# A change to a kernel

A Trainium2 kernel in Tile for eight cores. Each change is traced through the code before it is run; then its result is given, and at the end why.

## The inputs

From the reference program:

~~~python
D_MODEL = 1024
BATCH = 1
SEQ = 1024
DEPTH = 1
MEM_LEN = 256
EPS = 1e-6
SB_HEADS = 16
SB_HEAD_DIM = 64
SB_WIDTH = SB_HEADS * SB_HEAD_DIM
SB_BLOCK = 128
SSD_EXPAND = 2
SSD_INNER = SSD_EXPAND * D_MODEL
SSD_HEAD_DIM = 64
SSD_HEADS = SSD_INNER // SSD_HEAD_DIM
SSD_GROUPS = 4
SSD_HEADS_PER_GROUP = SSD_HEADS // SSD_GROUPS
SSD_STATE = 128
SSD_CONV = 4
SSD_CHUNK = 128
SSD_CONV_DIM = SSD_INNER + 2 * SSD_GROUPS * SSD_STATE
MEM_HEADS = 4
MEM_HEAD_DIM = 256
MEM_WIDTH = MEM_HEADS * MEM_HEAD_DIM
N_BRANCHES = 3
D_FF = 4 * D_MODEL
IN_SIZES = (3 * SB_WIDTH, SSD_INNER, SSD_CONV_DIM, SSD_HEADS, MEM_WIDTH, N_BRANCHES * D_MODEL)
D_IN_PROJ = int(sum(IN_SIZES))
SPLIT_POINTS = tuple(int(v) for v in np.cumsum(IN_SIZES)[:-1])
kernel_name = "hybrid_gated_stickbreak_ssd_memxattn_block"
_drawn_inputs = setup_float32
def setup_float32(seed: int = 0) -> dict:
    key = jax.random.key(0)
    ks = jax.random.split(key, 24)
    nrm = jax.random.normal
    f32 = jnp.float32
    def gain(k, n):
        return 1.0 + 0.05 * nrm(k, (DEPTH, n), f32)
    dt0 = jnp.exp(jax.random.uniform(ks[6], (DEPTH, SSD_HEADS), f32, minval=np.log(1e-3), maxval=np.log(1e-1)))
    dt_bias = dt0 + jnp.log(-jnp.expm1(-dt0))
    return {
        "x": nrm(ks[0], (BATCH, SEQ, D_MODEL), f32),
        "mem": nrm(ks[1], (BATCH, MEM_LEN, D_MODEL), f32),
        "norm_mix_pre": gain(ks[2], D_MODEL),
        "w_in": nrm(ks[3], (DEPTH, D_MODEL, D_IN_PROJ), f32) * D_MODEL ** -0.5,
        "conv_w": nrm(ks[4], (DEPTH, SSD_CONV, SSD_CONV_DIM), f32) * SSD_CONV ** -0.5,
        "conv_b": 0.02 * nrm(ks[5], (DEPTH, SSD_CONV_DIM), f32),
        "dt_bias": dt_bias,
        "a_log": jnp.log(jax.random.uniform(ks[7], (DEPTH, SSD_HEADS), f32, minval=1.0, maxval=16.0)),
        "d_skip": 1.0 + 0.1 * nrm(ks[8], (DEPTH, SSD_HEADS), f32),
        "ssd_norm": gain(ks[9], SSD_INNER),
        "norm_mem": gain(ks[10], D_MODEL),
        "w_mem_kv": nrm(ks[11], (DEPTH, D_MODEL, 2 * MEM_WIDTH), f32) * D_MODEL ** -0.5,
        "w_sb_out": nrm(ks[12], (DEPTH, SB_WIDTH, D_MODEL), f32) * SB_WIDTH ** -0.5,
        "w_ssd_out": nrm(ks[13], (DEPTH, SSD_INNER, D_MODEL), f32) * SSD_INNER ** -0.5,
        "w_mem_out": nrm(ks[14], (DEPTH, MEM_WIDTH, D_MODEL), f32) * MEM_WIDTH ** -0.5,
        "w_o": nrm(ks[15], (DEPTH, D_MODEL, D_MODEL), f32) * D_MODEL ** -0.5,
        "norm_mix_post": gain(ks[16], D_MODEL),
        "norm_mlp_pre": gain(ks[17], D_MODEL),
        "w_up": nrm(ks[18], (DEPTH, D_MODEL, D_FF), f32) * D_MODEL ** -0.5,
        "w_down": nrm(ks[19], (DEPTH, D_FF, D_MODEL), f32) * D_FF ** -0.5,
        "norm_mlp_post": gain(ks[20], D_MODEL),
    }
def setup_float32(seed=0):
    import zlib
    import numpy as np
    out = dict(_drawn_inputs(seed))
    spreads = {}
    factors = {'conv_b': 16.615, 'norm_mem': 8.0, 'd_skip': 7.632, 'ssd_norm': 8.0}
    for name, (base, spread) in spreads.items():
        noise = np.random.default_rng([zlib.crc32(name.encode()), seed]).standard_normal(out[name].shape)
        drawn = base * np.exp(spread * noise) if base else spread * noise
        out[name] = __import__('jax').numpy.asarray(drawn.astype(out[name].dtype))
    for name, factor in factors.items():
        out[name] = (out[name] * factor).astype(out[name].dtype)
    return out
def setup_inputs():
    return {k: jnp.asarray(v).astype(jnp.bfloat16) for k, v in setup_float32(0).items()}
~~~

## The kernel

This version passes the check below. Parts that the changes do not touch are left out, as marked.

~~~python
import contextlib
import concourse.bass as bass
from concourse import mybir
from concourse.replica_groups import get_cc_xor_peer_info
BF = mybir.dt.bfloat16
F32 = mybir.dt.float32
AF = mybir.ActivationFunctionType
OP = mybir.AluOpType
AX = mybir.AxisListType
EPS = 1e-6
ALL = [list(range(8))]
def input_shard_spec():
    return {}
def kernel(tc, ins, outs):
# ... lines 15 to 26 left out
    gid = pid // 2
    par = pid % 2
    V, S, G, T = nc.vector, nc.scalar, nc.gpsimd, nc.tensor
    def mm(o, lhsT, rhs, start, stop):
        return T.matmul(o, lhsT, rhs, start=start, stop=stop, skip_group_check=True)
    with tc.sbuf_pool(name="cst", bufs=1) as cst, tc.sbuf_pool(name="act", bufs=1) as act, tc.sbuf_pool(name="tmp", bufs=2) as tmp, \
# ... lines 33 to 35 left out
        def bank(dt=F32, pool=None):
            if pool is None:
                if mode[0] == 2:
                    mode[1] += 1
                    pool = pzp if mode[1] % 7 % 2 else psp
                else:
                    pool = (psp, pzp)[mode[0]]
            return pool.tile([128, 512] if dt == F32 else [128, 1024], dt, tag="b", name="b" + stg[0])
        mode = [2, 0]
        stg = ["0"]
        s2tag = dict(mem0="A", pr="A", mem1="B", prT="B", qT="C", cbm="C", mgb="C", kT="D", kTb="N", bt="D", mgT="D", h1b="E",
                     ysb="F", u2="F", carry0="G", bcm="E", sbr="G", carry1="H", fo="H", carry2="L", carry3="M", ymT="I", qa="J", qr="K")
        def s2(name, shape=(128, 1024), dt=BF):
            return act.tile(list(shape), dt, name=name, tag=s2tag[name])
        def wslot(cols, name):
            return wbig.tile([128, 8, cols], BF, name=name, tag="w")
        def wload(w, c0, cols, off, src=None):
# ... lines 53 to 68 left out
        wv = wslot(388, "wvdz")
        wload(wv, 0, 128, 2048 + pid * 128)
        wload(wv, 128, 4, 8192 + pid * 4)
        wx = wslot(384, "wx")
        wload(wx, 256, 128, 7168 + gid * 128 + par * 512)
        crow = cst.tile([15, 128], BF, name="crow")
# ... lines 75 to 79 left out
        wq, wk, wmq = wqk[:, :, 0:128], wqk[:, :, 128:256], wqk[:, :, 256:384]
        dtb = cst.tile([128, 4], BF, name="dtb")
        nc.sync.dma_start(out=dtb[:], in_=ins["dt_bias"][0, bass.ds(pid * 4, 4)].partition_broadcast(128))
        alg = cst.tile([128, 4], BF, name="alg")
        nc.sync.dma_start(out=alg[:], in_=ins["a_log"][0, bass.ds(pid * 4, 4)].partition_broadcast(128))
        me = []
# ... lines 86 to 89 left out
        wkk = wslot(256, "wkk")
# ... lines 91 to 100 left out
        nc.sync.dma_start(out=xo[:], in_=x[bass.ds(pid * 128, 128), :])
        gpost = cst.tile([128, 1024], BF, name="gpost")
        gmlp = cst.tile([128, 1024], BF, name="gmlp")
        nc.sync.dma_start(out=gpost[:], in_=ins["norm_mix_post"][0].partition_broadcast(128))
        nc.sync.dma_start(out=gmlp[:], in_=ins["norm_mlp_post"][0].partition_broadcast(128))
        def a2a(dst, src):
            with tc.collective(replica_groups=ALL, shared_outs=[dst], sems=1) as cc:
                cc.remote_dma_broadcast_einops(dst, src, remote_sem=cc.sems[0], rearrange="R p S f -> S p R f")
                cc.wait_inc(cc.sems[0], 16, acquire=[dst])
        chunks = {}
        def big(key, src, shape, tag=None):
            w = act.tile(shape, BF, name="wchunk_" + tag, tag=tag) if tag else wbig.tile(shape, BF, name="wchunk", tag="w")
            nc.sync.dma_start(out=w[:], in_=src)
            chunks[key] = w
        ident = cst.tile([128, 128], BF, name="ident")
        V.memset(ident[:], 1.0)
        tri = cst.tile([128, 128], BF, name="tri")
        V.memset(tri[:], 1.0)
        tril = cst.tile([128, 128], BF, name="tril")
        V.memset(tril[:], 1.0)
        ones = cst.tile([128, 128], BF, name="ones")
        V.memset(ones[:], 1.0)
        umat = cst.tile([128, 128], BF, name="umat")
        V.memset(umat[:], 1.0)
        G.affine_select(out=ident[:], in_=ident[:], compare_op=OP.is_equal, fill=0.0, base=0,
                        pattern=[[-1, 128]], channel_multiplier=1)
        G.affine_select(out=tri[:], in_=tri[:], compare_op=OP.is_ge, fill=0.0, base=0,
                        pattern=[[1, 128]], channel_multiplier=-1)
        G.affine_select(out=tril[:], in_=tril[:], compare_op=OP.is_gt, fill=0.0, base=0,
                        pattern=[[1, 128]], channel_multiplier=-1)
        G.affine_select(out=umat[:], in_=umat[:], compare_op=OP.is_gt, fill=0.0, base=0,
                        pattern=[[-1, 128]], channel_multiplier=1)
        nones = cst.tile([128, 128], BF, name="nones")
        V.memset(nones[:], -1.0)
        ntri = cst.tile([128, 128], BF, name="ntri")
        V.tensor_scalar(ntri[:], tril[:], 1.0, None, op0=OP.subtract)
        nmask = cst.tile([128, 128], BF, name="nmask")
        V.tensor_scalar(nmask[:], tril[:], 1.0, 1e30, op0=OP.subtract, op1=OP.mult)
        nhalf = cst.tile([128, 16], F32, name="nhalf")
        V.memset(nhalf[:], -0.5)
        epsc = cst.tile([128, 1], F32, name="epsc")
        V.memset(epsc[:], EPS)
        prm = cst.tile([128, 64], F32, name="prm")
        pp = bank(BF)
        T.transpose(pp[:, 0:40], prow[:], ident[0:40, 0:40])
        V.tensor_copy(prm[:, 0:40], pp[:, 0:40])
        g_mix, g_mem, g_mlp, g_ssd = prm[:, 0:8], prm[:, 8:16], prm[:, 16:24], prm[:, 24:40]
        exps, silus = [], []
        def switch(name, before):
            pre = S.preload_act_table_set(name)
            for i in before:
                tc.add_manual_dep(pre.ins, i.ins.name, mybir.DependencyInfo(
                    mybir.DependencyClass.NoSync, mybir.DependencyReason.DATA), reason="table set")
            est.enter_context(tc.issue_after(pre.ins))
        switch("natural_log_exp_and_others", [])
        stg[0] = "nrm"
        def rstd_pool(ms, n, nm):
            r = tmp.tile([128, n], F32, name="rs_" + nm, tag="rs_" + nm)
            G.tensor_scalar(r[:], ms, EPS, None, op0=OP.add)
            G.tensor_tensor(r[:], r[:], nhalf[:, 0:n], op=OP.pow)
            return r
        def norm_T(src, dst, gain, i):
            junk = tmp.tile([128, 1024], BF, name="junk", tag="junk", bufs=1)
            ms = tmp.tile([128, 1], F32, name="ms", tag="ms")
            S.activation(junk[:], src[:], AF.Square, scale=1.0 / 32.0, accum_out=ms[:])
            r = rstd_pool(ms[:], 1, "n")
            un = tmp.tile([128, 1024], BF, name="un", tag="un")
            V.tensor_scalar(un[:], src[:], r[:], None, op0=OP.mult)
            p = bank(BF)
            for k in range(8):
                T.transpose(p[:, k * 128:(k + 1) * 128], un[:, k * 128:(k + 1) * 128], ident[:])
            V.tensor_tensor(dst, p[:].rearrange("p (k t) -> p k t", k=8),
                            gain.unsqueeze(2).to_broadcast([128, 8, 128]), op=OP.mult)
        wu = pap.tile([128, 512], F32, name="wu", tag="ya")
        for i in range(90):
            mm(wu[:, 0:128], nones[:], nones[:], True, True)
        uTh = [act.tile([128, 8, 512], BF, name=f"uT{i}", tag=f"uT{i}") for i in range(2)]
        def uTs(k, t0, nt):
            o = t0 % 4 * 128
            return uTh[t0 // 4][:, k, o:o + nt * 128]
        def in_norm(h, pool):
            xs = xh[h]
            ms = tmp.tile([128, 4], F32, name="ms4_", tag="ms4_")
            for t in range(4):
                if t % 2:
                    j_ = tmp.tile([128, 1024], BF, name="jkb", tag="un")
                    V.scalar_tensor_tensor(j_[:], xs[:, t, :], 1.0 / 1024, xs[:, t, :], op0=OP.mult, op1=OP.mult,
                                           accum_out=ms[:, t:t + 1])
                else:
                    j_ = tmp.tile([128, 1024], BF, name="jka", tag="junk", bufs=1)
                    S.activation(j_[:], xs[:, t, :], AF.Square, scale=1.0 / 32.0, accum_out=ms[:, t:t + 1])
            S.activation(ms[:], ms[:], AF.Ln, bias=epsc[:])
            S.activation(ms[:], ms[:], AF.Exp, scale=-0.5)
            for t in range(4):
                V.tensor_scalar(xs[:, t, :], xs[:, t, :], ms[:, t:t + 1], None, op0=OP.mult)
            for k2 in range(4):
                p = bank(BF, pool)
                for t in range(4):
                    for kk in range(2):
                        k = 2 * k2 + kk
                        T.transpose(p[:, kk * 512 + t * 128:kk * 512 + (t + 1) * 128], xs[:, t, k * 128:(k + 1) * 128], ident[:])
                for kk in range(2):
                    k = 2 * k2 + kk
                    if kk:
                        V.tensor_scalar(uTh[h][:, k, :], p[:, kk * 512:kk * 512 + 512], g_mix[:, k:k + 1], None, op0=OP.mult)
                    else:
                        S.activation(uTh[h][:, k, :], p[:, kk * 512:kk * 512 + 512], AF.Copy, scale=g_mix[:, k:k + 1])
        qT = s2("qT")
        kT = [s2("kT"), s2("kTb")]
        vt = act.tile([128, 2, 8, 128], BF, name="vt", tag="vt")
        for i in range(2):
# ... lines 212 to 316 stand in the diff
                cwv = prm[:, 40 + 4 * j + w:41 + 4 * j + w]
                if w == 0:
                    V.tensor_scalar(acc[:], src, cwv, None, op0=OP.mult)
                else:
# ... lines 321 to 400 stand in the diff
                    h = 2 * h2 + hh
# ... lines 402 to 452 stand in the diff
        stg[0] = "conv"
        for h in range(2):
            for j in range(2):
                hs = slice(h * 512, (h + 1) * 512)
                silus.append(S.activation(xc[:, j, hs], xcv[:, j, hs], AF.Silu, bias=prm[:, 52 + j:53 + j]))
        stg[0] = "ssd"
        mode[0] = 1
        cbm = s2("cbm", (128, 8, 128))
        for c2 in range(2):
            p = bank()
            for cc in range(4):
                c = c2 * 4 + cc
                mm(p[:, cc * 128:(cc + 1) * 128], bct[:, 0, c * 128:(c + 1) * 128],
                   bct[:, 1, c * 128:(c + 1) * 128], cc == 0, cc == 3)
            V.tensor_tensor(cbm[:, c2 * 4:c2 * 4 + 4, :], p[:].rearrange("p (a b) -> p a b", a=4),
                            tri[:].unsqueeze(1).to_broadcast([128, 4, 128]), op=OP.mult)
        dcol = cst.tile([128, 2], F32, name="dcol")
        dsv = dsk[:].rearrange("p (t i) -> p t i", t=2)
        V.tensor_copy(dcol[0:64, :], dsv[0:64, :, 0])
        V.tensor_copy(dcol[64:128, :], dsv[64:128, :, 1])
        ddg = cst.tile([128, 2, 128], BF, name="ddg")
        for i in range(2):
            V.tensor_scalar(ddg[:, i, :], ident[:], dcol[:, i:i + 1], None, op0=OP.mult)
        xdt = act.tile([128, 8, 256], BF, name="xdt", tag="xdt")
        xe = act.tile([128, 8, 256], BF, name="xe", tag="xe")
        bt = s2("bt", (128, 8, 128))
        for c2 in range(4):
            p = bank(BF)
            for cc in range(2):
                for j in range(3):
                    c = 2 * c2 + cc
                    T.transpose(p[:, cc * 384 + j * 128: cc * 384 + (j + 1) * 128],
                                (bct[:, 0] if j == 2 else xc[:, j])[:, c * 128:(c + 1) * 128], ident[:])
            for cc in range(2):
                c = 2 * c2 + cc
                V.tensor_tensor(xdt[:, c, :].rearrange("p (h d) -> p h d", h=4),
                                p[:, cc * 384:cc * 384 + 256].rearrange("p (h d) -> p h d", h=4),
                                dt[:, 4 * c:4 * c + 4].unsqueeze(2).to_broadcast([128, 4, 64]), op=OP.mult)
                G.tensor_tensor(xe[:, c, :].rearrange("p (h d) -> p h d", h=4),
                                xdt[:, c, :].rearrange("p (h d) -> p h d", h=4),
                                ex[:, 1, c, :].unsqueeze(2).to_broadcast([128, 4, 64]), op=OP.mult)
            S.activation(bt[:, 2 * c2:2 * c2 + 2, :],
                         p[:, 0:768].rearrange("p (c a) -> p c a", c=2)[:, :, 256:384], AF.Copy)
        hst = act.tile([128, 256], F32, name="hst")
        V.memset(hst[:], 0.0)
        hy = act.tile([128, 2, 8, 256], BF, name="hy", tag="xr")
        hb, yg = hy[:, 0, :, :], hy[:, 1, :, :]
        for c in range(7):
            p = bank()
            mm(p[:, 0:256], bt[:, c, :], xe[:, c, :], True, True)
            V.tensor_tensor(hst[:].rearrange("p (h d) -> p h d", h=4), hst[:].rearrange("p (h d) -> p h d", h=4),
                            ex[:, 2, c, :].unsqueeze(2).to_broadcast([128, 4, 64]), op=OP.mult)
            V.tensor_tensor(hst[:], hst[:], p[:, 0:256], op=OP.add)
            G.tensor_copy(hb[:, c + 1, :], hst[:])
        for c in range(8):
            V.tensor_tensor(dec[:, c, :, :], dec[:, c, :, :], cbm[:, c, :].unsqueeze(1).to_broadcast([128, 4, 128]), op=OP.mult)
            p = bank()
            for i in range(2):
                mm(p[:, i * 128:(i + 1) * 128], xc[:, i, c * 128:(c + 1) * 128], ddg[:, i, :], i == 0, False)
            for h in range(4):
                mm(p[:, h * 64:(h + 1) * 64], dec[:, c, h, :], xdt[:, c, h * 64:(h + 1) * 64], False, False)
            if c > 0:
                mm(p[:, 256:512], bct[:, 1, c * 128:(c + 1) * 128], hb[:, c, :], False, True)
                yt = tmp.tile([128, 256], F32, name="yt", tag="yt")
                V.tensor_tensor(yt[:].rearrange("p (h d) -> p h d", h=4),
                                p[:, 256:512].rearrange("p (h d) -> p h d", h=4),
                                ex[:, 0, c, :].unsqueeze(2).to_broadcast([128, 4, 64]), op=OP.mult)
                V.tensor_tensor(yg[:, c, :], yt[:], p[:, 0:256], op=OP.add)
            else:
                V.tensor_copy(yg[:, c, :], p[:, 0:256])
        stg[0] = "z"
        mode[0] = 0
        zs = act.tile([128, 8, 256], BF, name="zs", tag="zs")
        for t in range(8):
            p = bank()
            for k in range(8):
                mm(p[:, 0:256], uTs(k, t, 1), wv[:, k, 132:388], k == 0, k == 7)
            silus.append(S.activation(zs[:, t, :], p[:, 0:256], AF.Silu))
            G.tensor_tensor(yg[:, t, :], yg[:, t, :], zs[:, t, :], op=OP.mult)
        ssr = act.tile([128, 8, 256], BF, name="ssr")
        a2a(ssr[:], yg)
        stg[0] = "gate"
        ga = act.tile([128, 8, 384], BF, name="ga", tag="ga")
        gr = act.tile([128, 8, 384], BF, name="gr")
        for t in range(8):
            p = bank()
            for k in range(8):
                mm(p[:, 0:384], uTs(k, t, 1), wg[:, k, :], k == 0, k == 7)
            silus.append(S.activation(ga[:, t, :], p[:, 0:384], AF.Tanh, scale=0.5))
            G.tensor_scalar(ga[:, t, :], ga[:, t, :], 0.5, 0.5, op0=OP.mult, op1=OP.add)
        a2a(gr[:], ga[:])
        switch("natural_log_exp_and_others", silus)
        mode[0] = 2
        stg[0] = "outp"
# ... lines 547 to 550 left out
        mgb = s2("mgb", (128, 1024))
        for h in range(2):
            big(("sb", h), w_sb[:, :, h * 512:(h + 1) * 512], [128, 8, 512])
# ... lines 554 to 558 left out
        for bi, key, src in ((0, "sb", sbr), (2, "mo", ymT)):
            for h in range(2):
                hs = slice(h * 512, (h + 1) * 512)
                p = bank()
# ... lines 563 to 570 left out
        stg[0] = "ssdn"
        sst = act.tile([128, 16, 128], BF, name="sst", tag="xdt")
        msg = tmp.tile([128, 4], F32, name="msg")
        junk = tmp.tile([128, 1024], BF, name="junk", tag="junk", bufs=1)
        for g in range(4):
            S.activation(junk[:, 0:512], ssr[:, 2 * g:2 * g + 2, :].rearrange("p a b -> p (a b)"), AF.Square,
                         scale=512.0 ** -0.5, accum_out=msg[:, g:g + 1])
# ... lines 578 to 587 left out
        stg[0] = "outp"
        for h in range(2):
            hs = slice(h * 512, (h + 1) * 512)
# ... lines 591 to 596 left out
        def transp4(src, dst, gain, h):
# ... lines 598 to 600 left out
            pv = p[:, 0:512].rearrange("p (a b) -> p a b", a=4)
# ... lines 602 to 611 left out
        stg[0] = "wo"
# ... lines 613 to 625 left out
        for h in range(2):
            hs = slice(h * 512, (h + 1) * 512)
# ... lines 628 to 634 left out
        u2 = s2("u2", (128, 8, 128))
        for h in range(2):
            hs = slice(h * 512, (h + 1) * 512)
            V.scalar_tensor_tensor(h1b[:, hs], mg2[:, hs], rm[:], xo[:, hs], op0=OP.mult, op1=OP.add)
            transp4(h1b, u2, g_mlp, h)
        for h in range(2):
            hs = slice(h * 512, (h + 1) * 512)
            G.tensor_scalar(h1[:, hs], mg2[:, hs], rm[:], None, op0=OP.mult)
            G.tensor_tensor(h1[:, hs], h1[:, hs], xo[:, hs], op=OP.add)
        stg[0] = "ffn"
# ... lines 645 to 676 left out
        for h in range(2):
            hs = slice(h * 512, (h + 1) * 512)
# ... lines 679 to 686 left out
        for h in range(2):
            hs = slice(h * 512, (h + 1) * 512)
            V.scalar_tensor_tensor(fo[:, h, :], fg[:, hs], rf[:], h1[:, hs], op0=OP.mult, op1=OP.add)
        with tc.collective(replica_groups=ALL, shared_outs=[t[:] for t in foa], sems=2) as cc:
            for arm in tc.SwitchCoreId([mybir.EngineType.Pool]):
                r = arm.logical % 8
                if r:
                    to = get_cc_xor_peer_info(arm.logical, r, node_id_4=arm.node_id_4)
                    for h in range(2):
                        cc.remote_dma(foa[h][:, r, :], fo[:, h, :], remote_sem=cc.sems[h], pid=to.peer_pid,
                                      routing_id=to.peer_routing_id, dma_engine_mask=to.peer_dma_mask)
                else:
                    cc.wait_entry_barrier(synchronizes=[t[:] for t in foa])
# ... lines 700 to 702 left out
                    for h in range(2):
                        cc.wait_inc(cc.sems[h], n, acquire=[foa[h][:]])
        ov = out[0].rearrange("(r p) c -> p r c", p=128)
        with tc.If(pid == 0):
            for h in range(2):
                hs = slice(h * 512, (h + 1) * 512)
                nc.sync.dma_start(out=ov[:, 0, hs], in_=fo[:, h, :])
            for h in range(2):
                hs = slice(h * 512, (h + 1) * 512)
                for a, b in ((1, 4), (4, 8)):
                    nc.sync.dma_start(out=ov[:, a:b, hs], in_=foa[h][:, a:b, :])
~~~

## The check

Each version is built for the chip and then run in the instruction-level simulator with its race detector on. The run must end, and the outputs must be finite and agree with the reference within bounds. A version can fail by a data race, a semaphore race, a deadlock, NaN or inf, wrong values, a read of memory that it has not written, or a refusal by the build. The simulator fills memory that was never written with NaN and refuses most reads of bytes that still belong to an earlier tile. Tile gives a tile its slot at its first write; tiles of one tag take their slots in the order in which the code first writes them, while other ready work may be reordered; a deadlock over slots is found when the kernel is built.

## Change 1, to the kernel above

~~~diff
--- before.py
+++ after.py
@@ -212,105 +212,68 @@
             G.memset(kT[i][64 - 64 * i:128 - 64 * i, :], 0.0)
             G.memset(vt[:, i, :, 64 - 64 * i:128 - 64 * i], 0.0)
         dtr = act.tile([128, 8, 4], F32, name="dtr")
-        def proj_qkv(h):
-            stg[0] = "qk"
-            for w in (wk, wq):
-                p = bank()
+        def proj_qk(h, w):
+            p = bank()
+            for k in range(8):
+                mm(p[:], w[:, k, :], uTs(k, h * 4, 4), k == 0, k == 7)
+            hs = slice(h * 512, (h + 1) * 512)
+            def evac():
+                if w is wk:
+                    V.tensor_copy(kT[0][0:64, hs], p[0:64, :])
+                    S.activation(kT[1][64:128, hs], p[64:128, :], AF.Copy)
+                else:
+                    V.tensor_scalar(qT[:, hs], p[:], 0.125, None, op0=OP.mult)
+            return evac
+        def proj_v(t0):
+            p = bank()
+            for i in range(2):
                 for k in range(8):
-                    mm(p[:], w[:, k, :], uTs(k, h * 4, 4), k == 0, k == 7)
-                hs = slice(h * 512, (h + 1) * 512)
-                with tc.high_priority():
-                    if w is wk:
-                        V.tensor_copy(kT[0][0:64, hs], p[0:64, :])
-                        S.activation(kT[1][64:128, hs], p[64:128, :], AF.Copy)
-                    else:
-                        V.tensor_scalar(qT[:, hs], p[:], 0.125, None, op0=OP.mult)
-            stg[0] = "vdt"
-            for t in range(4 * h + 3, 4 * h - 1, -1):
-                p = bank()
-                for k in range(8):
-                    mm(p[:, 0:132], uTs(k, t, 1), wv[:, k, 0:132], k == 0, k == 7)
-                with tc.high_priority():
-                    V.tensor_copy(vt[:, 0, t, 0:64], p[:, 0:64])
-                    S.activation(vt[:, 1, t, 64:128], p[:, 64:128], AF.Copy)
-                with tc.high_priority():
-                    V.tensor_tensor(dtr[:, t, :], p[:, 128:132], dtb[:], op=OP.add)
+                    mm(p[:, i * 132:i * 132 + 132], uTs(k, t0 + i, 1), wv[:, k, 0:132], i == 0 and k == 0, k == 7)
+            pv = p[:, 0:264].rearrange("p (t c) -> p t c", t=2)
+            def evac():
+                V.tensor_copy(vt[:, 0, t0:t0 + 2, 0:64], pv[:, :, 0:64])
+                S.activation(vt[:, 1, t0:t0 + 2, 64:128], pv[:, :, 64:128], AF.Copy)
+                V.tensor_tensor(dtr[:, t0:t0 + 2, :], pv[:, :, 128:132], dtb[:].unsqueeze(1).to_broadcast([128, 2, 4]), op=OP.add)
+            return evac
         mode[0] = 0
+        stg[0] = "nrm"
         in_norm(1, pzp)
-        proj_qkv(1)
+        stg[0] = "qk"
+        proj_qk(1, wk)()
+        proj_qk(1, wq)()
         stg[0] = "nrm"
         in_norm(0, psp)
-        proj_qkv(0)
-        stg[0] = "sb"
+        stg[0] = "vdt"
+        proj_v(6)()
+        proj_v(4)()
         ysb = s2("ysb", (128, 8, 128))
         carry = [s2(f"carry{i}") for i in range(4)]
         for c in carry:
             G.memset(c[:], 0.0)
-        yacc = [pap.tile([128, 512], F32, name=f"yacc{0}", tag="ya")]
-        for ch in (1, 0):
-            ya = yacc[0] if ch == 1 else pap.tile([128, 512], F32, name="yacc1", tag="ya")
-            first = [True, True]
-            for kb in range(4 * ch + 3, -1, -1):
-                q0 = max(kb * 128, ch * 512)
-                n = (ch + 1) * 512 - q0
-                o = q0 - ch * 512
-                diag = kb >= 4 * ch
-                for i in range(2):
-                    z = pzp.tile([128, 512], F32, tag="b", name="zb")
-                    mm(z[:, 0:n], kT[i][:, kb * 128:(kb + 1) * 128], qT[:, q0:q0 + n], True, not diag)
-                    if diag:
-                        mm(z[:, 0:128], ident[:], nmask[:], False, True)
-                    e = tmp.tile([128, 512], BF, name="e", tag="e", bufs=4)
-                    S.activation(e[:, 0:n], z[:, 0:n], AF.Exp)
-                    V.tensor_scalar(e[:, 0:n], e[:, 0:n], 2.0 ** 50, None, op0=OP.min)
-                    ll = e
-                    S.activation(ll[:, 0:n], e[:, 0:n], AF.Ln, bias=1.0)
-                    V.tensor_tensor(ll[:, 0:n], z[:, 0:n], ll[:, 0:n], op=OP.max)
-                    last = kb == 4 * ch + 3
-                    nc_ = n - 128 if diag else n
-                    mm(z[:, 0:n], ntri[:], ll[:, 0:n], False, nc_ == 0)
-                    c, cn = carry[i + 2 * (kb % 2)], carry[i + 2 * ((kb + 1) % 2)]
-                    if nc_ > 0:
-                        mm(z[:, n - nc_:n], nones[:], c[:, q0 + n - nc_:q0 + n], False, True)
-                    if kb > 0:
-                        V.tensor_tensor(cn[:, q0:q0 + n], c[:, q0:q0 + n], ll[:, 0:n], op=OP.add)
-                    wt = tmp.tile([128, 512], BF, name="wt", tag="wt", bufs=4)
-                    exps.append(S.activation(wt[:, 0:n], z[:, 0:n], AF.Exp))
-                    mm(ya[:, o:512], vt[:, i, kb, :], wt[:, 0:n], first[0], kb == 0 and i == 1)
-                    first[0] = False
-            V.tensor_copy(ysb[:, 4 * ch:4 * ch + 4, :], ya[:].rearrange("p (c t) -> p c t", c=4))
-        stg[0] = "ssdt"
         dt = act.tile([128, 32], F32, name="dt")
         da = act.tile([128, 32], BF, name="da")
-        dtf = dtr[:].rearrange("p c h -> p (c h)")
         de = tmp.tile([128, 32], F32, name="de")
-        with tc.high_priority():
-            S.activation(de[:], dtf, AF.Exp)
-            V.tensor_scalar(de[:], de[:], 2.0 ** 50, None, op0=OP.min)
-            S.activation(dt[:], de[:], AF.Ln, bias=1.0)
-            V.tensor_tensor(dt[:], dt[:], dtf, op=OP.max)
-            na = cst.tile([128, 4], F32, name="na")
-            S.activation(na[:], alg[:], AF.Exp)
-            V.tensor_scalar(na[:], na[:], -1.0, None, op0=OP.mult)
-            V.tensor_tensor(da[:].rearrange("p (c h) -> p c h", c=8), dt[:].rearrange("p (c h) -> p c h", c=8),
-                            na[:].unsqueeze(1).to_broadcast([128, 8, 4]), op=OP.mult)
-        p = bank()
-        mm(p[:, 0:32], tri[:], da[:], True, False)
-        mm(p[:, 32:64], umat[:], da[:], False, False)
-        mm(p[:, 64:96], ones[:], da[:], False, True)
+        na = cst.tile([128, 4], F32, name="na")
         ex = act.tile([128, 3, 8, 4], F32, name="ex")
-        with tc.high_priority():
-            S.activation(ex[:].rearrange("p a c h -> p (a c h)"), p[:, 0:96], AF.Exp)
-        stg[0] = "bc"
-        pp = bank(BF)
-        T.transpose(pp[:, 0:15], crow[:], ident[0:15, 0:15])
-        with tc.high_priority():
-            V.tensor_copy(prm[:, 40:55], pp[:, 0:15])
-            nbb = cst.tile([128, 1], F32, name="nbb")
-            V.tensor_scalar(nbb[:], prm[:, 54:55], -1.0, None, op0=OP.mult)
+        dec = act.tile([128, 8, 4, 128], BF, name="dec", tag="dec")
         xr = act.tile([128, 3, 1027], BF, name="xr", tag="xr")
         V.memset(xr[:, :, 0:3], 0.0)
-        def conv(dst, h, j):
+        nbb = cst.tile([128, 1], F32, name="nbb")
+        bcm = s2("bcm")
+        bcg = [wbig.tile([128, 8, 512], BF, name=f"bcg{h}", tag="w") for h in range(2)]
+        bct = act.tile([128, 2, 1024], BF, name="bct")
+        mT = act.tile([128, 8, 256], BF, name="mT", tag="mT")
+        kvm = act.tile([128, 512], BF, name="kvm")
+        kva = act.tile([128, 8, 512], BF, name="kva", tag="xc")
+        qa = s2("qa", (128, 8, 128))
+        qr = s2("qr", (128, 8, 128))
+        xcv = act.tile([128, 2, 1024], BF, name="xcv", tag="zs")
+        pr = s2("pr", (128, 4, 256))
+        prT = s2("prT", (128, 8, 128))
+        ymT = s2("ymT", (128, 8, 128))
+        nmx = tmp.tile([128, 4], F32, name="nmx")
+        sm = tmp.tile([128, 4], F32, name="sm")
+        def conv4(h, j, dst):
             acc = tmp.tile([128, 512], F32, name="acc", tag="tt")
             for w in range(4):
                 src = xr[:, j, w + h * 512:w + h * 512 + 512]
@@ -321,80 +284,132 @@
                     V.scalar_tensor_tensor(dst if w == 3 and dst is not None else acc[:], src, cwv, acc[:],
                                            op0=OP.mult, op1=OP.add)
             return acc
-        bcm = s2("bcm")
-        bcg = [wbig.tile([128, 8, 512], BF, name=f"bcg{h}", tag="w") for h in range(2)]
-        for h in range(2):
+        def xproj(h, j, c0):
+            stg[0] = "xbc"
             p = bank()
             for k in range(8):
-                mm(p[:], wx[:, k, 256:384], uTs(k, h * 4, 4), k == 0, k == 7)
-            with tc.high_priority():
-                V.tensor_copy(xr[:, 2, 3 + h * 512:3 + (h + 1) * 512], p[:])
-        for h in range(2):
-            with tc.high_priority():
-                acc = conv(None, h, 2)
+                mm(p[:], wx[:, k, c0:c0 + 128], uTs(k, h * 4, 4), k == 0, k == 7)
+            return lambda: V.tensor_copy(xr[:, j, 3 + h * 512:3 + (h + 1) * 512], p[:])
+        def seg(c):
+            stg[0] = "ssdt"
+            dtri = tmp.tile([128, 4, 128], BF, name="dtri", tag="dtri")
+            G.tensor_tensor(dtri[:], tri[:].unsqueeze(1).to_broadcast([128, 4, 128]),
+                            da[:, 4 * c:4 * c + 4].unsqueeze(2).to_broadcast([128, 4, 128]), op=OP.mult)
+            p = bank()
+            mm(p[:], umat[:], dtri[:].rearrange("p a b -> p (a b)"), True, True)
+            return lambda: exps.append(S.activation(dec[:, c, :, :].rearrange("p a b -> p (a b)"), p[:], AF.Exp))
+        def mainq():
+            stg[0] = "qk"
+            yield 2.1, proj_qk(0, wk)
+            yield 1.1, proj_v(2)
+            yield 1.1, proj_v(0)
+            yield 2.1, xproj(0, 2, 256)
+            yield 2.1, xproj(1, 2, 256)
+            stg[0] = "qk"
+            yield 2.1, proj_qk(0, wq)
+            stg[0] = "memq"
+            for h in (0, 1):
+                p = bank()
+                for k in range(8):
+                    mm(p[:], wmq[:, k, :], uTs(k, h * 4, 4), k == 0, k == 7)
+                def ev(h=h, p=p):
+                    V.tensor_scalar(qa[:, h * 4:h * 4 + 4, :], p[:].rearrange("p (a b) -> p a b", a=4), 1.0 / 16, None, op0=OP.mult)
+                    if h:
+                        a2a(qr[:], qa[:])
+                yield 2.1, ev
+            for u in range(4):
+                h, j = u // 2, u % 2
+                yield 2.1, xproj(h, j, j * 128)
+                yield .26, seg(2 * u)
+                yield .26, seg(2 * u + 1)
+        def sideq():
+            nop = lambda: None
+            stg[0] = "bc"
+            pp = bank(BF)
+            T.transpose(pp[:, 0:15], crow[:], ident[0:15, 0:15])
+            def ev():
+                V.tensor_copy(prm[:, 40:55], pp[:, 0:15])
+                V.tensor_scalar(nbb[:], prm[:, 54:55], -1.0, None, op0=OP.mult)
+                S.activation(na[:], alg[:], AF.Exp)
+                V.tensor_scalar(na[:], na[:], -1.0, None, op0=OP.mult)
+            yield 0, ev
+            for t in range(2):
+                junk = tmp.tile([128, 1024], BF, name="junk", tag="junk", bufs=1)
+                ms = tmp.tile([128, 1], F32, name="ms", tag="ms")
+                S.activation(junk[:], me[t][:], AF.Square, scale=1.0 / 32.0, accum_out=ms[:])
+                r = rstd_pool(ms[:], 1, "n")
+                yield 0, nop
+                un = tmp.tile([128, 1024], BF, name="un", tag="un")
+                V.tensor_scalar(un[:], me[t][:], r[:], None, op0=OP.mult)
+                yield 0, nop
+                stg[0] = "kv"
+                p = bank(BF)
+                for k in range(8):
+                    T.transpose(p[:, k * 128:(k + 1) * 128], un[:, k * 128:(k + 1) * 128], ident[:])
+                def ev(p=p, t=t):
+                    V.tensor_tensor(mT[:, :, t * 128:(t + 1) * 128], p[:].rearrange("p (k t) -> p k t", k=8),
+                                    g_mem.unsqueeze(2).to_broadcast([128, 8, 128]), op=OP.mult)
+                yield .55, ev
+            yield 0, nop
+            stg[0] = "kv"
+            p = bank()
+            for k in range(8):
+                mm(p[:, 0:256], wkk[:, k, 0:128], mT[:, k, :], k == 0, False)
+            for t in range(2):
+                for k in range(8):
+                    mm(p[:, 256 + t * 128:384 + t * 128], mT[:, k, t * 128:(t + 1) * 128], wkk[:, k, 128:256], False, k == 7)
+            def ev2():
+                V.tensor_copy(kvm[:], p[:])
+                with tc.collective(replica_groups=ALL, shared_outs=[kva[:]], sems=1) as cc:
+                    cc.remote_dma_broadcast_einops(kva[:], kvm[:], remote_sem=cc.sems[0], repeat="R p f -> S p R f")
+                    cc.wait_inc(cc.sems[0], 16, acquire=[kva[:]])
+            yield 2.2, ev2
+            dtf = dtr[:].rearrange("p c h -> p (c h)")
+            S.activation(de[:], dtf, AF.Exp)
+            yield 0, nop
+            V.tensor_scalar(de[:], de[:], 2.0 ** 50, None, op0=OP.min)
+            yield 0, nop
+            S.activation(dt[:], de[:], AF.Ln, bias=1.0)
+            yield 0, nop
+            V.tensor_tensor(dt[:], dt[:], dtf, op=OP.max)
+            V.tensor_tensor(da[:].rearrange("p (c h) -> p c h", c=8), dt[:].rearrange("p (c h) -> p c h", c=8),
+                            na[:].unsqueeze(1).to_broadcast([128, 8, 4]), op=OP.mult)
+            yield 0, nop
+            stg[0] = "ssdt"
+            p = bank()
+            mm(p[:, 0:32], tri[:], da[:], True, False)
+            mm(p[:, 32:64], umat[:], da[:], False, False)
+            mm(p[:, 64:96], ones[:], da[:], False, True)
+            yield .1, lambda: S.activation(ex[:].rearrange("p a c h -> p (a c h)"), p[:, 0:96], AF.Exp)
+            yield "bc"
+            for h in range(2):
+                acc = conv4(h, 2, None)
+                yield 0, nop
                 sg = tmp.tile([128, 512], F32, name="sg", tag="tt")
                 S.activation(sg[:], acc[:], AF.Exp, bias=nbb[:], scale=-1.0)
+                yield 0, nop
                 V.tensor_scalar(sg[:], sg[:], 2.0 ** 50, None, op0=OP.min)
+                yield 0, nop
                 S.activation(sg[:], sg[:], AF.Ln, bias=1.0)
                 exps.append(S.activation(sg[:], sg[:], AF.Exp, scale=-1.0))
+                yield 0, nop
                 V.scalar_tensor_tensor(bcm[:, h * 512:(h + 1) * 512], acc[:], prm[:, 54:55], sg[:], op0=OP.add, op1=OP.mult)
-        stg[0] = "kv"
-        mT = act.tile([128, 8, 256], BF, name="mT", tag="mT")
-        for t in range(2):
-            with tc.high_priority():
-                norm_T(me[t], mT[:, :, t * 128:(t + 1) * 128], g_mem, t)
-        kvm = act.tile([128, 512], BF, name="kvm")
-        p = bank()
-        for k in range(8):
-            mm(p[:, 0:256], wkk[:, k, 0:128], mT[:, k, :], k == 0, False)
-        for t in range(2):
-            for k in range(8):
-                mm(p[:, 256 + t * 128:384 + t * 128], mT[:, k, t * 128:(t + 1) * 128], wkk[:, k, 128:256], False,
-                   k == 7)
-        with tc.high_priority():
-            V.tensor_copy(kvm[:], p[:])
-        kva = act.tile([128, 8, 512], BF, name="kva", tag="xc")
-        with tc.collective(replica_groups=ALL, shared_outs=[kva[:]], sems=1) as cc:
-            inc = cc.remote_dma_broadcast_einops(kva[:], kvm[:], remote_sem=cc.sems[0], repeat="R p f -> S p R f")
-            cc.wait_inc(cc.sems[0], 16, acquire=[kva[:]])
-        stg[0] = "memq"
-        qa = s2("qa", (128, 8, 128))
-        for h in (0, 1):
-            p = bank()
-            for k in range(8):
-                mm(p[:], wmq[:, k, :], uTs(k, h * 4, 4), k == 0, k == 7)
-            with tc.high_priority():
-                V.tensor_scalar(qa[:, h * 4:h * 4 + 4, :], p[:].rearrange("p (a b) -> p a b", a=4), 1.0 / 16, None,
-                                op0=OP.mult)
-        qr = s2("qr", (128, 8, 128))
-        a2a(qr[:], qa[:])
-        bct = act.tile([128, 2, 1024], BF, name="bct")
-        with tc.collective(replica_groups=ALL, shared_outs=[t[:] for t in bcg], sems=2) as cc:
+                yield 0, nop
+            yield "qm"
+            with tc.collective(replica_groups=ALL, shared_outs=[t[:] for t in bcg], sems=2) as cc:
+                for h in range(2):
+                    cc.remote_dma_broadcast_einops(bcg[h][:], bcm[:, h * 512:(h + 1) * 512], remote_sem=cc.sems[h],
+                                                   repeat="R p f -> S p R f")
+                for h in range(2):
+                    cc.wait_inc(cc.sems[h], 16, acquire=[bcg[h][:]])
             for h in range(2):
-                cc.remote_dma_broadcast_einops(bcg[h][:], bcm[:, h * 512:(h + 1) * 512], remote_sem=cc.sems[h],
-                                               repeat="R p f -> S p R f")
-            for h in range(2):
-                cc.wait_inc(cc.sems[h], 16, acquire=[bcg[h][:]])
-        for h in range(2):
-            nc.sync.dma_start(out=bct[:, :, h * 512:(h + 1) * 512], in_=bcg[h][:, bass.ds(gid * 2, 2), :])
-        stg[0] = "xbc"
-        xc = act.tile([128, 2, 1024], BF, name="xc", tag="xc")
-        dec = act.tile([128, 8, 4, 128], BF, name="dec", tag="dec")
-        def seg(c):
-            dtri = tmp.tile([128, 4, 128], BF, name="dtri", tag="dtri")
-            with tc.high_priority():
-                G.tensor_tensor(dtri[:], tri[:].unsqueeze(1).to_broadcast([128, 4, 128]),
-                                da[:, 4 * c:4 * c + 4].unsqueeze(2).to_broadcast([128, 4, 128]), op=OP.mult)
-            p = bank()
-            mm(p[:], umat[:], dtri[:].rearrange("p a b -> p (a b)"), True, True)
-            with tc.high_priority():
-                exps.append(S.activation(dec[:, c, :, :].rearrange("p a b -> p (a b)"), p[:], AF.Exp))
-        yms = [None]
-        def mem_attn():
+                nc.sync.dma_start(out=bct[:, :, h * 512:(h + 1) * 512], in_=bcg[h][:, bass.ds(gid * 2, 2), :])
+            yield "u0"
+            conv4(0, 0, xcv[:, 0, 0:512])
+            yield "u1"
+            conv4(0, 1, xcv[:, 1, 0:512])
+            yield "u2"
             stg[0] = "memattn"
-            pr = s2("pr", (128, 4, 256))
-            nmx = tmp.tile([128, 4], F32, name="nmx")
-            sm = tmp.tile([128, 4], F32, name="sm")
             for h2 in range(2):
                 p = bank()
                 for hh in range(2):
@@ -402,51 +417,152 @@
                     for j in range(2):
                         mm(p[:, hh * 256:(hh + 1) * 256], qr[:, 2 * h + j, :], kva[:, 2 * h + j, 0:256],
                            hh == 0 and j == 0, j == 1)
-                V.tensor_reduce(nmx[:, 2 * h2:2 * h2 + 2], p[:].rearrange("p (a b) -> p a b", a=2), axis=AX.X, op=OP.max)
-                V.tensor_scalar(nmx[:, 2 * h2:2 * h2 + 2], nmx[:, 2 * h2:2 * h2 + 2], -1.0, None, op0=OP.mult)
-                for hh in range(2):
-                    h = 2 * h2 + hh
-                    exps.append(S.activation(pr[:, h, :], p[:, hh * 256:(hh + 1) * 256], AF.Exp, bias=nmx[:, h:h + 1],
-                                             accum_out=sm[:, h:h + 1]))
+                def ev(p=p, h2=h2):
+                    V.tensor_reduce(nmx[:, 2 * h2:2 * h2 + 2], p[:].rearrange("p (a b) -> p a b", a=2), axis=AX.X, op=OP.max)
+                    V.tensor_scalar(nmx[:, 2 * h2:2 * h2 + 2], nmx[:, 2 * h2:2 * h2 + 2], -1.0, None, op0=OP.mult)
+                    for hh in range(2):
+                        h = 2 * h2 + hh
+                        exps.append(S.activation(pr[:, h, :], p[:, hh * 256:(hh + 1) * 256], AF.Exp, bias=nmx[:, h:h + 1],
+                                                 accum_out=sm[:, h:h + 1]))
+                yield .55, ev
+            yield 0, nop
             V.reciprocal(sm[:], sm[:])
             V.tensor_tensor(pr[:], pr[:], sm[:].unsqueeze(2).to_broadcast([128, 4, 256]), op=OP.mult)
-            yield
+            yield 0, nop
             stg[0] = "memattn"
-            prT = s2("prT", (128, 8, 128))
             p = bank(BF)
             for h in range(4):
                 for j in range(2):
                     T.transpose(p[:, (2 * h + j) * 128:(2 * h + j + 1) * 128], pr[:, h, j * 128:(j + 1) * 128], ident[:])
-            V.tensor_copy(prT[:].rearrange("p a b -> p (a b)"), p[:])
-            yield
+            yield .55, lambda p=p: V.tensor_copy(prT[:].rearrange("p a b -> p (a b)"), p[:])
+            yield 0, nop
             stg[0] = "memattn"
-            ymT = yms[0] = s2("ymT", (128, 8, 128))
             for h2 in range(2):
                 p = bank()
                 for q in range(4):
-                    s = h2 * 4 + q
-                    h = s // 2
+                    s_ = h2 * 4 + q
+                    h = s_ // 2
                     for j in range(2):
-                        mm(p[:, q * 128:(q + 1) * 128], kva[:, s, 256 + j * 128:384 + j * 128], prT[:, 2 * h + j, :],
+                        mm(p[:, q * 128:(q + 1) * 128], kva[:, s_, 256 + j * 128:384 + j * 128], prT[:, 2 * h + j, :],
                            q == 0 and j == 0, j == 1)
-                V.tensor_copy(ymT[:, h2 * 4:h2 * 4 + 4, :], p[:].rearrange("p (a b) -> p a b", a=4))
-            yield
-        xcv = act.tile([128, 2, 1024], BF, name="xcv", tag="zs")
-        ma = mem_attn()
-        for u in range(4):
-            h, j = u // 2, u % 2
-            if u:
-                next(ma)
-            stg[0] = "xbc"
-            p = bank()
-            for k in range(8):
-                mm(p[:], wx[:, k, j * 128:(j + 1) * 128], uTs(k, h * 4, 4), k == 0, k == 7)
-            with tc.high_priority():
-                V.tensor_copy(xr[:, j, 3 + h * 512:3 + (h + 1) * 512], p[:])
-            conv(xcv[:, j, h * 512:(h + 1) * 512], h, j)
-            seg(2 * u)
-            seg(2 * u + 1)
-        ymT = yms[0]
+                yield .55, lambda p=p, h2=h2: V.tensor_copy(ymT[:, h2 * 4:h2 * 4 + 4, :], p[:].rearrange("p (a b) -> p a b", a=4))
+            conv4(1, 0, xcv[:, 0, 512:1024])
+            yield "u3"
+            conv4(1, 1, xcv[:, 1, 512:1024])
+        units = []
+        for ch in (1, 0):
+            for kb in range(4 * ch + 3, -1, -1):
+                for i in range(2):
+                    q0 = max(kb * 128, ch * 512)
+                    units.append(dict(ch=ch, kb=kb, i=i, q0=q0, n=(ch + 1) * 512 - q0, o=q0 - ch * 512, diag=kb >= 4 * ch))
+        yac = {}
+        NU = len(units)
+        wsum = sum(0.4 + u["n"] / 512 for u in units)
+        def s_z(u):
+            z = u["z"] = pzp.tile([128, 512], F32, tag="b", name="zb")
+            n, kb = u["n"], u["kb"]
+            mm(z[:, 0:n], kT[u["i"]][:, kb * 128:(kb + 1) * 128], qT[:, u["q0"]:u["q0"] + n], True, not u["diag"])
+            if u["diag"]:
+                mm(z[:, 0:128], ident[:], nmask[:], False, True)
+        def s_exp1(u):
+            n = u["n"]
+            u["e"] = tmp.tile([128, 512], BF, name="e", tag="e", bufs=4)
+            S.activation(u["e"][:, 0:n], u["z"][:, 0:n], AF.Exp)
+            V.tensor_scalar(u["e"][:, 0:n], u["e"][:, 0:n], 2.0 ** 50, None, op0=OP.min)
+        def s_ln(u):
+            n, e = u["n"], u["e"]
+            S.activation(e[:, 0:n], e[:, 0:n], AF.Ln, bias=1.0)
+        def s_max(u):
+            n, e, q0 = u["n"], u["e"], u["q0"]
+            V.tensor_tensor(e[:, 0:n], u["z"][:, 0:n], e[:, 0:n], op=OP.max)
+            if u["kb"] > 0:
+                c, cn = carry[u["i"] + 2 * (u["kb"] % 2)], carry[u["i"] + 2 * ((u["kb"] + 1) % 2)]
+                V.tensor_tensor(cn[:, q0:q0 + n], c[:, q0:q0 + n], e[:, 0:n], op=OP.add)
+        def s_tri(u):
+            n, q0 = u["n"], u["q0"]
+            m = n - 128 if u["diag"] else n
+            mm(u["z"][:, 0:n], ntri[:], u["e"][:, 0:n], False, m == 0)
+            if m > 0:
+                c = carry[u["i"] + 2 * (u["kb"] % 2)]
+                mm(u["z"][:, n - m:n], nones[:], c[:, q0 + n - m:q0 + n], False, True)
+        def s_exp2(u):
+            n = u["n"]
+            u["w"] = tmp.tile([128, 512], BF, name="wt", tag="wt", bufs=4)
+            exps.append(S.activation(u["w"][:, 0:n], u["z"][:, 0:n], AF.Exp))
+        def s_av(u):
+            ch, kb, i = u["ch"], u["kb"], u["i"]
+            new = ch not in yac
+            if new:
+                yac[ch] = pap.tile([128, 512], F32, name="yacc", tag="ya")
+            ya = yac[ch]
+            mm(ya[:, u["o"]:512], vt[:, i, kb, :], u["w"][:, 0:u["n"]], new, kb == 0 and i == 1)
+            if kb == 0 and i == 1:
+                late.append(lambda: V.tensor_copy(ysb[:, 4 * ch:4 * ch + 4, :], ya[:].rearrange("p (c t) -> p c t", c=4)))
+        late = []
+        mq, sq = mainq(), sideq()
+        done = {"main": 0.0, "n": 0, "blk": None, "mend": False, "send": False}
+        gate_at = {"bc": 6, "qm": 9, "u0": 11, "u1": 14, "u2": 15, "u3": 20}
+        def run_side():
+            if done["send"]:
+                return
+            if done["blk"] is not None:
+                if done["n"] < gate_at[done["blk"]]:
+                    return
+                done["blk"] = None
+            try:
+                r = next(sq)
+            except StopIteration:
+                done["send"] = True
+                return
+            if isinstance(r, str):
+                done["blk"] = r
+                run_side()
+            else:
+                done["main"] += r[0]
+                late.append(r[1])
+        def fill(target):
+            todo = late[:]
+            late.clear()
+            for f in todo:
+                f()
+            if todo:
+                done["n"] = done["m"]
+            run_side()
+            run_side()
+            while done["main"] < target and not done["mend"]:
+                try:
+                    r = next(mq)
+                except StopIteration:
+                    done["mend"] = True
+                    break
+                done["main"] += r[0]
+                done["m"] = done.get("m", 0) + 1
+                late.append(r[1])
+        done["m"] = 0
+        stg[0] = "sb"
+        EN = mybir.EngineType
+        with tc.manual_schedule(engines={EN.PE, EN.Activation, EN.DVE}):
+            acc_w = 0.0
+            for t in range(NU + 3):
+                if t >= 2 and t - 2 < NU:
+                    s_tri(units[t - 2])
+                if t < NU:
+                    s_z(units[t])
+                if t >= 3:
+                    s_av(units[t - 3])
+                if t >= 1 and t - 1 < NU:
+                    s_ln(units[t - 1])
+                    s_max(units[t - 1])
+                if t >= 2 and t - 2 < NU:
+                    s_exp2(units[t - 2])
+                if t < NU:
+                    s_exp1(units[t])
+                    acc_w += 0.4 + units[t]["n"] / 512
+                fill(32.0 * acc_w / wsum)
+            while not (done["mend"] and done["send"]) or late:
+                fill(1e9)
+        xc = act.tile([128, 2, 1024], BF, name="xc", tag="xc")
+        stg[0] = "sb"
         sbr = s2("sbr", (128, 8, 128))
         a2a(sbr[:], ysb[:])
         switch("silu_and_others", exps)
~~~

### Trace

1. The diff, hunk by hunk.
 - `proj_qkv` becomes `proj_qk` and `proj_v`. Each returns a deferred evacuation. `proj_v` packs two row tiles into one bank (columns 0:264) and writes `vt` and `dtr[:, t0:t0+2, :]`.
 - Before the attention only `proj_qk(1, wk)`, `proj_qk(1, wq)`, `proj_v(6)` and `proj_v(4)` run.
 - Tiles `dt`, `da`, `de`, `na`, `ex`, `dec`, `xr`, `bcm`, `bcg`, `kva`, `qa`, `xcv`, `pr` and others are declared early under their old tags.
 - The conv, seg, memory attention, dt and bc work moves into the generators `mainq` and `sideq`.
 - The stick-breaking loop is cut into stages `s_z` to `s_av` over 24 units.
 - `fill` interleaves the generators, under `manual_schedule` for PE, Activation and DVE.

2. `proj_v` bank flags. Start is set only at `i == 0 and k == 0`. The second tile's columns 132:264 then find clear bits, overwrite, and afterwards accumulate. The Trainium skill's PSUM page states that a first_mm clears the bits of the whole 2 KiB bank, so this packing on disjoint columns is sound.

3. Unit pipeline. In trip t, `s_z(t)` comes before `s_exp2(t-2)`, so z of t-2, t-1 and t are live: three `pzp` slots. The pool depths are in left-out lines. `e` is written at t and last read by `s_tri` at t+2, three live of 4. `wt` is written at t+2 and read at t+3, two of 4. `yacc` for ch 0 is first written at t=19 by unit 16. Unit 15's `s_av` at t=18 queues the `ysb` copy, and the `fill` of t=18 flushes it. One `ya` slot suffices.

4. Carry. `s_max` of unit u runs at u+1 and writes `cn`. The next kb of the same i is unit u+2, whose `s_tri` runs at u+4. Does writing `cn` destroy a carry still needed? `cn` at kb is the buffer kb+1 read. That read was `s_tri(u-2)`, in trip u, before the write in trip u+1. Closed.

5. Now the filler, with numbers. `wsum` = 24·0.4 + (13 + 5) = 27.6, so the target is 1.1594·`acc_w`. The weights per unit are 0.65, 0.65, 0.9, 0.9, 1.15, 1.15, 1.4, and so on. Targets: t0 0.75, t1 1.51, t2 2.55, t3 3.59, t4 4.93, t5 6.26, t6 7.88. Each `fill` flushes `late`, then calls `run_side()` twice, then takes main items while `done["main"] < target`.

6. `sideq` yields in order: (1) prm/na; (2) junk/rstd, t=0; (3) un; (4) transposes, .55; (5), (6) and (7) the same for t=1; (8) nop; (9) the kv matmuls, 2.2; (10) `S.activation(de[:], dtf, AF.Exp)`; (11) min; (12) Ln; (13) max and `da`; (14) the `ex` matmuls. The first gate string is `"bc"`, after (14). Nothing gates (10) on main items.

7. By hand:
 - t0: side 1, 2. main 0 < 0.75, so main item 1 (`proj_qk(0, wk)`) is taken: 2.1.
 - t1: flush. Side 3, 4: 2.65 ≥ 1.51, no main item.
 - t2: side 5, 6. 2.65 ≥ 2.55, none.
 - t3: side 7, 8: 3.2 < 3.59, so item 2 (`proj_v(2)`) is taken: 4.3, stop.
 - t4: the flush evacuates `proj_v(2)`, which writes `dtr[:, 2:4, :]`. Side 9 raises main to 6.5. Side 10 issues `S.activation(de[:], dtf, AF.Exp)`. 6.5 ≥ 4.93, no main item.
 - t5: side 11, 12. 6.5 ≥ 6.26, none.
 - t6: side 13, 14: 6.6 < 7.88, so item 3 (`proj_v(0)`) is taken only here; its evacuation is flushed at t7.

8. Who has written `dtr` when (10) is traced? `dtf` is `dtr[:].rearrange("p c h -> p (c h)")`, all 32 columns. Writers so far: `proj_v(6)` rows 6:8, `proj_v(4)` rows 4:6, `proj_v(2)` rows 2:4. Rows 0:2, columns 0:8 of `dtf`, come from `proj_v(0)`, which is traced two trips later.
 Could an earlier line fill them? `dtr = act.tile([128, 8, 4], F32, name="dtr")` has no memset in the printed lines, and its only writers are the `proj_v` evacuations. Could the scheduler move the write ahead? Dependencies follow the order traced: the later write is ordered behind this read, and Activation and DVE are held to manual order. The suspicion stands. (10) reads 8 columns of bytes never written under this tile, and (13) reads them again in the `max`.

9. The margin is not rounding. Item 3 would have had to be taken by t3, which needs a target above 4.3 against 3.59. The removed `proj_qkv(0)` had written all of `dtr` before the `ssdt` block; the new interleaving drops that order.

10. Remaining places, briefly. `kT` columns 0:512 are first read by unit 8 at t=8, and item 1 is flushed at t1. `vt` rows 2:4 are flushed at t4, before `s_av` of unit 8 at t=11; rows 0:2 at t7, before t=15. `seg(0)` follows nine main items, while `da` is traced at t6, so it is written first, though from the bad `dtr`. Main and side costs total 25.28 + 6.15 = 31.43, under the final target 32, so main items run out by t23 and the 1e9 fill does not pile them up. Bank depths for `psp` rest on left-out lines; the busy early trip t6 has three outstanding (`ex`, item 3, item 4). No cycle shows in the printed lines.

11. Weighing. The read of `dtr[:, 0:2, :]` before `proj_v(0)` is certain on every schedule, because the trace order itself is wrong. No build-time failure is shown. The run should stop at that `Exp`, on memory never written. If the simulator lets the read through, the NaN filling goes on into `de`. The forecast is a read of unwritten memory, with NaN as the nearest alternative label.

Verdict before the run: it reads memory that it has not written, or goes out of bounds (chance of passing: 5 in 100).

### Result

The version read memory that it had not written, or went out of bounds.

~~~text
concourse.bass_interp.WorkerFailure: Worker process crashed during simulation: 1 (exit code 1), 2 (exit code 1), 3 (exit code 1), 4 (exit code 1), 5 (exit code 1), 6 (exit code 1), 7 (exit code 1), 8 (exit code 1)
Worker 1 raised RuntimeError: Attempt to read data for sbuf tensor dtr_301 (id: 40) accessed memory that's partially uninitialized
(The other workers' errors are in this exception's `raised`, and on stderr.)
~~~

## Trying a fix

Steps 6 to 8 found this: `dtr_301` is the tile whose `[:, 0:2, :]` part `proj_v(0)` has not written when the `Exp` into `de` reads it, on all eight workers. The repair must hold that side item until main item 3 is flushed.

~~~diff
--- before.py
+++ after.py
@@ -365,4 +365,5 @@
                     cc.wait_inc(cc.sems[0], 16, acquire=[kva[:]])
             yield 2.2, ev2
+            yield "dt"
             dtf = dtr[:].rearrange("p c h -> p (c h)")
             S.activation(de[:], dtf, AF.Exp)
@@ -502,5 +503,5 @@
         mq, sq = mainq(), sideq()
         done = {"main": 0.0, "n": 0, "blk": None, "mend": False, "send": False}
-        gate_at = {"bc": 6, "qm": 9, "u0": 11, "u1": 14, "u2": 15, "u3": 20}
+        gate_at = {"dt": 3, "bc": 6, "qm": 9, "u0": 11, "u1": 14, "u2": 15, "u3": 20}
         def run_side():
             if done["send"]:
~~~

Item 3 is taken at t6 and flushed at t7, before `run_side`, so the `Exp` reads a whole `dtr`. `da` is traced at t8, and `seg(0)` follows at t14. The `ex` matmuls move to t9, beside item 6; from t10 the order is unchanged. At most three `psp` banks are outstanding in any `fill`. The risk is a second fault hidden until now, in the `psp`, `w` or collective order that rests on left-out lines. Chance of passing: 77 in 100.

The patched version passed the check.

The pass confirms that a gate ahead of the read of `dtr` ends the fault, and no second one showed. The message lists eight crashed workers but prints the read error of worker 1 alone; "on all eight workers" rests on the code, whose trace order is the same for all. The gate cures the order (not run on a chip) and adds none beyond it; it only starts the `de` chain three trips later. The try's "from t10 the order is unchanged" misses one instruction: the `Exp` into `ex` is now flushed at t10, where the change alone flushed it at t7. After that flush the order is the change's own.

## Why change 1 failed

The rule is the check's own: most reads of memory not yet written fail, this `Exp`'s among them, and a write traced later cannot serve an earlier read. Before the change, `proj_qkv(1)` and then `proj_qkv(0)` wrote every row of `dtr` ahead of the `ssdt` block. A chip would be harmed too: by the code, the step sizes of row tiles 0 and 1 would come from leftover bytes (not run).

The trace in hindsight. The forecast was right, and by the real cause. Step 8 decided it, on the trip counts of step 7.

The arithmetic of steps 5 and 7 holds. Step 9's "had written all of `dtr`" is false of `proj_qkv(0)` alone: `proj_qkv(1)` wrote rows 4:8 and `proj_qkv(0)` rows 0:4. Step 3 counts one too many twice. Its "three live of 4" for `e` is two, since in trip t `s_tri(t-2)` reads its `e` before `s_exp1(t)` writes a new one. Its "two of 4" for `wt` is one, since `s_av(t-3)` comes before `s_exp2(t-2)`. Neither slip touches the verdict.

Step 10's "three outstanding (`ex`, item 3, item 4)" holds: after item 3 main is 7.7, below 7.88, so item 4 is also taken at t6.

Steps 3 and 10 left pool depths to left-out lines; the pass of the patched version settles that doubt for the check.

To carry over. When straight-line producers and consumers are split into separately paced generators, run the pacing arithmetic trip by trip and confirm that each read is traced after the flush of every write that supplies the bytes it reads. A gate can ensure this, and so can the pacing itself; a read of the whole buffer needs all of its producers, not just most of them.
